# A change to a kernel

A Trainium2 kernel in raw Bass. Each change is traced through the code before it is run; then its result is given, and at the end why.

## The inputs

From the reference program:

~~~python
D_MODEL = 1024
BATCH = 1
SEQ = 256
DEPTH = 1
N_META = 16
D_MIX = 2 * D_MODEL
EPS = 1e-6
HG_WIDTH = D_MIX // 2
HG_DK = 128
HG_HEADS = HG_WIDTH // 128
HG_DV = HG_WIDTH // HG_HEADS
HG_KEY = HG_HEADS * HG_DK
HG_CHUNK = 16
M2_WIDTH = D_MIX - HG_WIDTH
M2_HEADDIM = 64
M2_HEADS = M2_WIDTH // M2_HEADDIM
M2_STATE = 128
M2_GROUPS = 2
M2_HPG = M2_HEADS // M2_GROUPS
M2_GN = M2_GROUPS * M2_STATE
M2_XBC = M2_WIDTH + 2 * M2_GN
M2_CONV = 4
M2_CHUNK = 64
DT_MIN = 1e-3
DT_MAX = 1e-1
D_FF = 2816
FFN_CONV = 3
PROJ_SIZES = (HG_KEY, HG_KEY, HG_WIDTH, HG_WIDTH, M2_WIDTH, M2_XBC, M2_HEADS)
D_PROJ = sum(PROJ_SIZES)
PROJ_SPLITS = tuple(int(v) for v in np.cumsum(PROJ_SIZES)[:-1])
HEAD_DIM = 64
N_ATT_HEADS = 6
N_KV_GROUPS = 2
ATT_WIDTH = N_ATT_HEADS * HEAD_DIM
KV_WIDTH = N_KV_GROUPS * HEAD_DIM
N_IDX_HEADS = 8
IDX_DIM = 32
TOPK_MAX = 256
Q_BLOCK = 128
CONV_CHANNELS = 384
SHORT_CONV_K = 3
N_CROSS_HEADS = 4
CROSS_WIDTH = N_CROSS_HEADS * HEAD_DIM
MEM_LEN = 256
def setup_inputs(seed=0):
    out = dict(first_inputs(seed))
    for name, value in second_inputs(seed + 1).items():
        if name != "x":
            out[name + "_2"] = value
    return out
def setup_inputs(seed=0):
    import zlib
    import numpy as np
    out = dict(_drawn_inputs(seed))
    spreads = {}
    factors = {'hg_lb_logits': 6.203,
     'ffn_conv_b': 2.864,
     'b_gate_2': 8.0,
     'g_mem_2': 8.0,
     'g_ffn_2': 4.085,
     'g_final_2': 2.729}
    for name, (base, spread) in spreads.items():
        noise = np.random.default_rng([zlib.crc32(name.encode()), seed]).standard_normal(out[name].shape)
        drawn = base * np.exp(spread * noise) if base else spread * noise
        out[name] = jnp.asarray(drawn.astype(out[name].dtype))
    for name, factor in factors.items():
        out[name] = (out[name] * factor).astype(out[name].dtype)
    return out
~~~

## The kernel

This version passes the check below. Parts that the changes do not touch are left out, as marked.

~~~python
from contextlib import ExitStack
from dataclasses import dataclass
import numpy as np
P = 128
D = 1024
KD = D // P
META, SEQ = 16, 256
T1 = META + SEQ
T2 = SEQ
SKIP = META - 2
T1F = T1 - SKIP
FF = 2816
MF = FF // P
HEADS = 8
CHUNK = 16
NCH = T1 // CHUNK
WIN = 2 * CHUNK
M2H = 16
EPS = 1e-6
TOPK = 64
IDX_HEADS = 8
ROT_A, ROT_I = 8, 4
THETA = 500000.0
FILL = -3.0e38
TAKEN = -3.4e38
PENALTY = -1.0e30
NB = T2 // P
C_Q, C_F, C_I, C_G, C_Z, C_X, C_B, C_C, C_DT = 0, 1024, 2048, 3072, 4096, 5120, 6144, 6400, 6656
C2_Q, C2_K, C2_V, C2_QI, C2_KI, C2_WI, C2_BG, C2_CG, C2_U, C2_QC, C2_GATE = (
    0, 384, 512, 640, 896, 928, 936, 1320, 1704, 2088, 2344)
VEC_PARTS = [("norm1", 8), ("hg_norm", 8), ("m2_conv", 48), ("m2_conv_b", 12), ("m2_norm", 8), ("m2_d", 8),
             ("norm2", 8), ("final1", 8), ("f1_conv", 132), ("f1_conv_b", 44), ("lb", 16), ("b_gate", 24),
             ("short", 9), ("g_mix", 8), ("g_mem", 8), ("g_ffn", 8), ("f2_conv", 132), ("g_final", 8)]
VEC, NVEC = {}, 0
# ... lines 35 to 37 left out
CON_PARTS = [("ident", P), ("ones", T1), ("reset", 2 * T1), ("eps", 1),
             ("rot_a", P), ("rot_i", P), ("cos_a", T2), ("sin_a", T2), ("cos_i", T2), ("sin_i", T2)]
CON, NCON = {}, 0
# ... lines 41 to 44 left out
NRAW, NSPLIT, SLAB = 4, 3, 2048
NSQ = 3
STAT = 7
BLOCKS = [(0, T1, P), (T1, T1 - P, P), (2 * T1 - P, T1 - 2 * P, T1 - 2 * P)]
# ... lines 49 to 84 left out
def columns(w, c, n, k0=0, nk=KD):
    return w[k0 * P:(k0 + nk) * P, c:c + n].rearrange("(k p) n -> p k n", p=P)
def make_slabs(A):
    slabs = []
    def add(w, col, tiles, x, tokens, nk=KD, wk0=0, first=True, last=True):
        width = sum(m for _, _, m in tiles)
        c0, parts = 0, []
        for kind, arg, m in tiles:
            parts.append((kind, arg, c0, m))
            c0 += m
        slabs.append(Slab(len(slabs), nk, width, [(0, width, columns(w, col, width, wk0, nk), 0, P)],
                          x, tokens, parts, first, last))
    def pieces(tiles, x="g"):
        c0, ps, parts = 0, [], []
        for kind, arg, m, cols in tiles:
            for off, w, col in cols:
                ps.append((c0 + off, w, columns(A["w_in_2"], col, w), 0, P))
            parts.append((kind, arg, c0, m))
            c0 += m
        slabs.append(Slab(len(slabs), KD, c0, ps, x, T2, parts))
    add(A["w_in"], C_DT, [("dt", 0, M2H)], "n1", T1)
    for p in range(4):
        for kind, col in (("f", C_F), ("q", C_Q), ("v", C_I), ("g", C_G)):
# ... lines 108 to 110 left out
    for kind, q in (("z", 0), ("z", 1), ("x", 0), ("x", 1), ("a", 0), ("z", 2), ("x", 2), ("a", 1), ("z", 3),
                    ("x", 3), ("a", 2), ("a", 3)):
# ... lines 113 to 125 left out
            def q_tile(r):
                return "q2", r, P, [(0, 64, C2_Q + 64 * r), (64, 64, C2_Q + 64 * (3 + r))]
# ... lines 128 to 154 left out
        for q in range(4):
            for k0, nk in ((0, 8), (8, 8), (16, 6)):
                add(A[down], 256 * q, [("down%d" % tag, 2 * q + i, P) for i in range(2)], "act%d.%d" % (tag, k0), T2,
                    nk=nk, wk0=k0, first=k0 == 0, last=k0 == 16)
    return slabs
def low_engine(n, half):
    return "vector" if n < 35 else "pool"
def plan(slabs):
    order, made = [], set()
    def put(*stage):
        order.append(stage)
        made.add(stage)
    background, held_back = [], []
    def later(stage, ticks=4):
        held_back.append([ticks, stage])
    def flush():
        while held_back:
            put(*held_back.pop(0)[1])
    def advance():
        for g in list(background):
            if next(g, "end") == "end":
                background.remove(g)
    def tick(steps):
        for h in list(held_back):
            h[0] -= 1
            if h[0] <= 0:
                held_back.remove(h)
                put(*h[1])
        for _ in range(steps):
            advance()
    def finish(*gens):
        for g in gens:
            while g in background:
                tick(1)
    primed, ran, turn = [0, 0], [0], [0]
    main_banks = [0, 1, 2]
    open_banks, on_bank, bank_of = {}, {}, {}
# ... lines 192 to 236 left out
    def norm_tile(name, k, parts=True, ticks=3):
        if parts:
            put("part", name, k)
        put("square", name, k)
        if k == (3 if name in ("s0", "s1") else KD - 1):
            later(("sum", name), ticks)
    def norm_finish(name):
        if ("sum", name) not in made:
            flush()
        put("fin", name)
    def after_xbc(m):
        for step in ("taps", "tanh", "out"):
            yield
            put("xbc_" + step, m)
        pads.remove(m)
    def after_z(m):
        yield
        put("z_silu", m)
    def after_ffn(tag, kind, m):
        yield
        put("f_taps", tag, kind, m)
        yield
        if kind == "gate":
            put("f_silu", tag, m)
            return
        put("f_mul", tag, m)
        yield
        put("f_high", tag, m)
        yield
        put("f_low", tag, m)
    pads, ropes = [], {}
    def read(n, i, kind, arg):
        if kind == "xbc":
            while len(pads) == 2:
                advance()
            pads.append(arg)
        if kind in ("q2", "qi", "k", "ki") and len(ropes) >= 4 and ropes[len(ropes) - 4] not in made:
            flush()
        put("read", n, i)
        made.add((kind, arg))
        if kind == "xbc":
            background.append(after_xbc(arg))
        elif kind == "z":
            background.append(after_z(arg))
        elif kind == "ob":
            norm_tile("n2", arg)
        elif kind[:-1] in ("gate", "val"):
            background.append(after_ffn(int(kind[-1]), kind[:-1], arg))
        elif kind == "down1":
            norm_tile("f", arg, parts=False)
        elif kind == "down2":
            norm_tile("o", arg, parts=False)
        elif kind == "wo":
            norm_tile("h", arg)
        elif kind in ("q2", "qi", "k", "ki"):
            ropes[len(ropes)] = ("rotate", kind, arg)
            later(("rotate", kind, arg), 7)
        elif kind == "wi":
            later(("turn_wi",))
        elif kind == "v2":
            later(("turn_v",), 7)
        elif kind == "vm" and arg == 1:
            later(("turn_vm",), 10)
# ... lines 300 to 319 left out
    def q_silu(p):
        yield
        put("q_tanh", p)
        yield
        put("q_silu", p)
# ... lines 325 to 366 left out
    def hg_pair(p):
        for j in range(2):
            yield from hg_head(2 * p + j)
    def hg_parts():
        while ("head_norm", HEADS - 1) not in made:
            yield
        for h in range(HEADS):
            put("mixA", h)
            yield
# ... lines 376 to 395 left out
    def m2_scores():
        while ("head_norm", HEADS - 1) not in made:
            yield
        for g in range(2):
            while ("xbc_out", 8 + g) not in made or ("xbc_out", 10 + g) not in made:
                yield
            for _ in range(2):
                yield
            put("cb", g)
            yield
    def m2_heads():
        def ready(h):
            m = h // 2
            return ("xbc_out", m) in made and ("cb", m // 4) in made and ("z_silu", m) in made
# ... lines 410 to 456 left out
    def mem_norm():
        for k in range(KD):
            norm_tile("m", k, ticks=12)
            for _ in range(5):
                yield
        while ("sum", "m") not in made:
            yield
        norm_finish("m")
    def between():
        norm_finish("f")
        put("final1", 0)
        for k in range(KD):
            if k + 1 < KD:
                put("final1", k + 1)
            norm_tile("g", k, ticks=50)
            yield
# ... lines 473 to 490 left out
    def attend(*units):
        active, waiting, since = [], list(units), 4
        while active or waiting:
            if waiting and since >= 4:
                active.append(waiting.pop(0))
                since = 0
            for u in list(active):
                if next(u, "end") == "end":
                    active.remove(u)
            since += 1
            yield
# ... lines 502 to 553 left out
    for kind, q in (("x", 0), ("x", 1), ("a", 0), ("z", 2), ("x", 2), ("a", 1), ("z", 3), ("x", 3), ("a", 2), ("a", 3)):
        while kind in "zx" and q >= 2 and ("m_gate", 2 * q - 3) not in made:
# ... lines 556 to 596 left out
        kind, at = stage[0], stage[1:]
# ... lines 598 to 648 left out
    def __init__(self, engine):
        self.e, self.passed = engine, {}
    def wait_ge(self, sem, value):
        if value > self.passed.get(sem.name, 0):
            self.e.wait_ge(sem, value)
            self.passed[sem.name] = value
def build_program(nc, A, out):
    from concourse import mybir
    F, R, I32 = mybir.dt.float32, mybir.dt.float32r, mybir.dt.int32
    ALU, ACT, AX = mybir.AluOpType, mybir.ActivationFunctionType, mybir.AxisListType
    MUL, ADD, SUB, MAX, MIN = ALU.mult, ALU.add, ALU.subtract, ALU.max, ALU.min
    ctx = ExitStack()
    with ctx:
        top = [(nc.sbuf_base + 63) // 64 * 64]
        LIMIT = nc.sbuf_top - 64
        def place(name, shape, dt, cursor):
            t = nc.alloc_sbuf_tensor_at(name, list(shape), dt, offset=cursor[0])
            cursor[0] += (int(np.prod(shape[1:])) * 4 + 63) // 64 * 64
            assert cursor[0] <= LIMIT, (name, cursor[0], LIMIT)
            return t
        def keep(name, shape, dt=F):
            return place(name, shape, dt, top)
# ... lines 671 to 677 left out
        H = keep("H", [P, KD, T1])
        XH, XL = keep("XH", [P, KD, T1], R), keep("XL", [P, KD, T1], R)
        SQ = keep("SQ", [P, NSQ, T1])
        ACC = keep("ACC", [P, T1])
# ... lines 682 to 684 left out
        conv_half = keep("conv_half", [P, 60])
        phase = top[0]
        def con_(name, w, rows=P):
            return con[0:rows, CON[name]:CON[name] + w]
        def vcol(name, i):
            return vec[:, VEC[name] + i:VEC[name] + i + 1]
# ... lines 691 to 694 left out
        banks = [ctx.enter_context(nc.psum_tensor(f"bank{i}", [P, 512], F)) for i in range(8)]
        cur = [phase]
# ... lines 697 to 701 left out
        kinv, kend, v_ = (place(n, [P, 2 * WP], F, cur) for n in ("hg_kinv", "hg_kend", "hg_v"))
# ... lines 703 to 708 left out
        score = [place(f"hg_score{i}", [P, T1], F, cur) for i in range(2)]
        state = place("hg_state", [P, NCH // 2, P], F, cur)
        hg_end = cur[0]
        cur = [after_outputs]
        MAH, MAL = place("MAH", [P, 8, T1], R, cur), place("MAL", [P, 8, T1], R, cur)
        MBH, MBL = place("MBH", [P, 8, T1], R, cur), place("MBL", [P, 8, T1], R, cur)
        Z_ = place("m2_Z", [P, 4, T1], F, cur)
        cur = [max(cur[0], hg_end)]
        zth = place("m2_zth", [P, T1], F, cur)
        mpad = place("m2_pad", [P, 2, T1 + 3], F, cur)
        mcv = place("m2_cv", [P, 2, T1], F, cur)
        mth = place("m2_th", [P, 2, T1], F, cur)
        BC = place("m2_BC", [P, 4, T1], F, cur)
        CBW = T1 + 144 + 16
        CBT = place("m2_CBT", [P, 2, CBW], F, cur)
        dtT = place("m2_dtT", [P, 3 * M2H], F, cur)
        nacT = place("m2_nacT", [P, 3 * M2H], F, cur)
        DT = [place(f"m2_dt{i}", [M2H, T1], F, cur) for i in range(4)]
        ac_mid = place("m2_ac_mid", [M2H, T1], R, cur)
        ac_parts, pick = place("m2_ac_parts", [80, T1], R, cur), place("m2_pick", [80, M2H], R, cur)
        over = [phase]
        SEG = [place(f"m2_SEG{i}", [P, CBW], F, c) for i, c in enumerate((over, cur))]
        MT = [place(f"m2_MT{i}", [P, CBW], F, c) for i, c in enumerate((over, cur))]
        XTOK = place("m2_XTOK", [P, 3 * P], F, over)
        X_ = place("m2_X", [P, 4, T1], F, over)
        Y_ = place("m2_Y", [P, 4, T1], F, over)
        rg = place("m2_rg", [P, T1], F, over)
        assert over[0] <= after_outputs
        cur = [phase]
        AH, AL = place("AH", [P, MF, T2], R, cur), place("AL", [P, MF, T2], R, cur)
        fcv = place("ff_cv", [P, 4, T2], F, cur)
        MEMR = place("MEMR", [P, KD, T2], F, cur)
        MEMH, MEML = place("MEMH", [P, KD, T2], R, cur), place("MEML", [P, KD, T2], R, cur)
        mem_rstd = place("mem_rstd", [P, T2], F, cur)
        MACC = place("mem_acc", [P, T2], F, cur)
        MSQ = place("mem_sq", [P, T2], F, cur)
        cur = [phase]
# ... lines 746 to 764 left out
        PT = place("PT", [P, 2, 4 * P], F, cur)
        CG = place("CG", [P, 3, T2], F, cur)
# ... lines 767 to 770 left out
        YAH, YAL = place("YAH", [P, 3, T2], R, cur), place("YAL", [P, 3, T2], R, cur)
        YCH, YCL = place("YCH", [P, 3, T2], R, cur), place("YCL", [P, 3, T2], R, cur)
        YMH, YML = place("YMH", [P, 2, T2], R, cur), place("YML", [P, 2, T2], R, cur)
        G2 = place("G2", [P, 24, T2], F, cur)
        cur = [phase]
        MG = place("MG", [P, KD, T2], F, cur)
        MGH, MGL = place("MGH", [P, KD, T2], R, cur), place("MGL", [P, KD, T2], R, cur)
        assert cur[0] <= temps_end
        def con2_(name, w):
            return con2[:, CON[name] - NCON1:CON[name] - NCON1 + w]
        slabs = make_slabs(A)
        order, bank_of = plan(slabs)
# ... lines 783 to 788 left out
        S = {name: ctx.enter_context(nc.semaphore(name)) for name in total}
        L = {name: ctx.enter_context(nc.semaphore("landed_" + name))
             for name in ("vec", "h0", "h1", "con", "mask", "heads", "mem", "con2", "out", *("raw%d" % i for i in range(NRAW)))}
        S["lb_v"], S["lb_a"], S["zeros"] = (ctx.enter_context(nc.semaphore(n)) for n in ("lb_v", "lb_a", "zeros"))
        def at(name, *stage, back=0):
            return S[name], value[(name, *stage)] - back
        tile_of = {t[:2]: (s.n, i) for s in slabs for i, t in enumerate(s.tiles) if s.last}
# ... lines 796 to 800 left out
        xbc_turn = {a: i for i, (_, a) in enumerate([t[:2] for s in slabs for t in s.tiles if t[0] == "xbc"])}
        xbc_nth = {i: a for a, i in xbc_turn.items()}
# ... lines 803 to 808 left out
        def evicted(kind, arg):
            return at("evict", "read", *tile_of[kind, arg])
        def lowered(n, half):
            return at("low_" + low_engine(n, half), "low", n, half)
        def tile_done(n, i):
            return at("tile", "mm", n, i, slabs[n].nk - 1)
        def view(t, s):
            return t[:, 0:s.nk * s.width].rearrange("p (k n) -> p k n", k=s.nk)
        def half_of(s, half):
            middle, end = (s.nk + 1) // 2 * s.width, s.nk * s.width
            return slice(0, middle) if half == 0 else slice(middle, end)
        OPERANDS = {"n1": (XH, XL, 0), "mixA": (MAH, MAL, SKIP), "mixB": (MBH, MBL, SKIP), "n2": (XH, XL, 0),
# ... lines 821 to 840 left out
        NORMS = {"n1": (T1, "norm1", ACC, D, rstd, STAT, None), "s0": (T1, None, ACC, 4 * P, rg, STAT, "n1"),
# ... lines 842 to 845 left out
        def norm_source(name, k):
            if name == "n1":
                return H[:, k, :]
            if name == "n2":
                return H[:, k, SKIP:]
            if name == "m":
                return MEMR[:, k, :]
            if name[0] == "s":
                return Y_[:, k, :]
            return H2[k]
        def norm_ready(name, k):
            if name == "n1":
                return L["h%d" % (k // 4)], 16
            if name == "m":
                return L["mem"], 16
            if name == "g":
                return at("final1", "final1", k)
            if name[0] == "s":
                return at("m_mul", "m_gate", 4 * int(name[1]) + k)
            return evicted({"n2": "ob", "f": "down1", "h": "wo", "o": "down2"}[name], k)
        def norm_last(name):
            return 3 if name[0] == "s" else KD - 1
        def adder(name):
            return "add_g" if name == "g" else "add_m" if name == "m" else "add_v"
        IN_BANKS = {"n2": (4, 5), "f": (4, STAT), "h": (4, STAT), "o": (4, STAT), "m": (5, 6)}
        def square_to(name, k):
            T, acc = NORMS[name][0], NORMS[name][2]
            if k == 0:
                return acc[:, 0:T]
            if name in IN_BANKS and k < KD - 1:
                return banks[IN_BANKS[name][k % 2]][:, 0:T]
            return MSQ[:, 0:T] if name == "m" else SQ[:, k % NSQ, 0:T]
        def square_free(name, k):
            ring = 2 if name in IN_BANKS else NSQ
            if k - ring >= 1 and not (name in IN_BANKS and k == KD - 1):
                return at(adder(name), "square", name, k - ring)
            before = NORMS[name][6]
            return at("sum", "sum", before) if before else None
        def hg_half(t, j):
            return t[:, j * T1:(j + 1) * T1]
        def chunks(t):
            return t.rearrange("p (c s) -> p c s", s=CHUNK)
        def padded(t):
            return t.rearrange("p (c s) -> p c s", s=WIN)[:, :, 0:CHUNK]
        def head_parts(h):
            p, j = divmod(h, 2)
            return p, j, kend[:, j * WP:(j + 1) * WP], v_[:, j * WP:(j + 1) * WP], qdec[p % 2][:, j * T1:(j + 1) * T1]
        def seg_halves(t):
            return t[:, 0:416], t[0:16, 416:432]
        def conv_at(kind, m):
            g, col = int(kind[-1]), m + (MF if kind[:-1] == "val" else 0)
            return g, col, "f%d_conv" % g
        def conv_shift(g, k):
            if g == 1:
                return slice(0, T2), slice(T1F - T2 - 2 + k, T1F - 2 + k)
            return slice(2 - k, T2), slice(0, T2 - 2 + k)
        def ffn_bank(g, what, m):
            return banks[bank_of[tile_of["%s%d" % (what, g), m]]]
        def bank_free(n, i):
            kind, arg = slabs[n].tiles[i][:2]
            if kind[:-1] == "gate":
                return at("f_av", "f_mul", int(kind[-1]), arg)
            if kind[:-1] == "val":
                return at("f_l", "f_low", int(kind[-1]), arg)
            if kind in ("mg1", "mg2"):
                return at("mg_v" if kind == "mg1" else "mg_l", "read", n, i)
            return at("evict", "read", n, i)
        def rope_to(kind, arg):
            return kiT[:] if kind == "ki" else kT[:] if kind == "k" else (qiT if kind == "qi" else qT)[:, arg, :]
        def unit_parts(kind, r, e, n):
            half = slice(64 * e, 64 * e + 64)
            if kind == "s":
                return half, qT[half, r, n * P:(n + 1) * P], kT[half, 0:(n + 1) * P], (n + 1) * P
            return half, qcT[half, r, n * P:(n + 1) * P], kmT[half, r, :], T2
        MUL_HALF = 0.5
# ... lines 921 to 943 left out
        def tensor_program(engine):
            pe = Engine(engine)
            def mm(o, lhsT, rhs, start, stop):
                return engine.matmul(o, lhsT, rhs, start=start, stop=stop, skip_group_check=True)
            stat_free = None
            for stage in order:
# ... lines 950 to 1066 left out
                elif kind == "head_sum":
                    pe.wait_ge(*at("head_a", "head_end", a[0]))
                    mm(banks[STAT][:, 0:T1], ones[:, 0:P], SQ[:, a[0] % NSQ, 0:T1], True, True).then_inc(S["head_sum"])
                elif kind == "cb":
                    g = a[0]
                    pe.wait_ge(*at("xout", "xbc_out", 8 + g))
                    pe.wait_ge(*at("xout", "xbc_out", 10 + g))
                    if g == 0:
                        pe.wait_ge(*at("mean_a", "head_mean", HEADS - 1, back=1))
                    else:
                        pe.wait_ge(*at("cb_v", "cb", 0))
                    for jt, (c0, w, rows) in enumerate(BLOCKS):
                        ins = mm(banks[STAT][0:rows, c0:c0 + w], BC[:, g, jt * P:jt * P + rows], BC[:, 2 + g, jt * P:jt * P + w],
                                 jt == 0, True)
                    ins.then_inc(S["cb_p"])
                elif kind == "m_spread":
                    h = a[0]
                    pe.wait_ge(*at("dt_v", "dt", 6))
                    if h:
                        pe.wait_ge(*at("m_seg", "m_seg", h - 1))
                    else:
                        pe.wait_ge(*at("head_v", "head_out", HEADS - 1, 3))
                    pe.wait_ge(*at("dt_a", "dt", 8))
                    pe.wait_ge(*at("dt_v", "dt", 8))
                    mm(banks[4][:, 0:T1], pick[:, h:h + 1].to_broadcast([80, P]), ac_parts[:], True, True
                       ).then_inc(S["m_spread"])
                elif kind == "m_xturn":
                    m = a[0]
                    pe.wait_ge(*at("xout", "xbc_out", m))
                    if m:
                        pe.wait_ge(*at("m_xcopy", "m_xcopy", m - 1))
# ... lines 1098 to 1100 left out
                elif kind == "m_out":
                    h = a[0]
                    e, M = h % 2, MT[h % 2]
                    pe.wait_ge(*at("m_decay", "m_decay", h))
                    pe.wait_ge(*at("m_xcopy", "m_xcopy", h // 2))
                    if h >= 2:
                        pe.wait_ge(*at("m_gate", "m_gate", h // 2 - 1))
                    for jt, (c0, w, rows) in enumerate(BLOCKS):
                        ins = mm(banks[5][64 * e:64 * e + 64, jt * P:T1], XTOK[0:rows, jt * P + 64 * e:jt * P + 64 * e + 64],
# ... lines 1110 to 1194 left out
        def scalar_program(engine):
            act = Engine(engine)
            def fn(o, i, func, scale=1.0, bias=0.0):
                return engine.activation(o, i, func, bias=bias, scale=scale)
# ... lines 1199 to 1204 left out
            for stage in order:
# ... lines 1206 to 1230 left out
                elif kind == "fin":
                    T, _, _, n, factor, b, _ = NORMS[a[0]]
                    act.wait_ge(*at("sum", "sum", a[0]))
                    act.wait_ge(L["con"], 16)
                    fn(lnv[:, 0:T], banks[b][:, 0:T], ACT.Ln, scale=1.0 / n, bias=eps).then_inc(S["fin"])
                    act.wait_ge(*at("fin", "fin", a[0], back=1))
                    if a[0] == "s1":
# ... lines 1238 to 1240 left out
                        act.wait_ge(*at("evict", "read", last_of[x], len(slabs[last_of[x]].tiles) - 1))
                    elif a[0] == "g":
                        act.wait_ge(*at("final1", "final1", KD - 1))
                    fn(factor[:, 0:T], lnv[:, 0:T], ACT.Exp, scale=-0.5).then_inc(S["fin"])
                elif kind == "read":
                    n, i = a
                    what, arg = slabs[n].tiles[i][:2]
                    if what == "xbc":
                        j = xbc_turn[arg] % 2
                        act.wait_ge(*at("evict", *stage))
                        act.wait_ge(S["lb_v"], 8)
                        if xbc_turn[arg] >= 2:
                            act.wait_ge(*at("xout", "xbc_out", xbc_nth[xbc_turn[arg] - 2]))
                        fn(mcv[:, j, :], mpad[:, j, 3:3 + T1], ACT.Identity, scale=conv_half[:, 36 + arg:37 + arg],
                           bias=conv_half[:, 48 + arg:49 + arg]).then_inc(S["xcv"])
                    elif what[:-1] in ("gate", "val"):
                        g, col, conv = conv_at(what, arg)
                        u = ffn_turn[what, arg]
                        act.wait_ge(*at("evict", *stage))
                        if u >= 4:
# ... lines 1261 to 1263 left out
                        if g == 1:
                            fn(o, i_, ACT.Identity, scale=w, bias=vcol("f1_conv_b", col)).then_inc(S["f_cv"])
                        else:
                            fn(o, i_, ACT.Copy, scale=w).then_inc(S["f_cv"])
                    elif what == "u":
                        act.wait_ge(*at("u_v", *stage, back=2))
                        fn(ccv[:, arg, :], cpad[:, 2:], ACT.Copy, scale=vcol("short", 6 + arg)).then_inc(S["u_a"])
                    elif what == "bg":
                        act.wait_ge(*at("bg_v", *stage))
# ... lines 1273 to 1350 left out
                elif kind == "head_root":
                    h = a[0]
                    r, before = SQ[:, h % NSQ, :], SQ[:, (h - 1) % NSQ, :]
                    act.wait_ge(*at("mean_a", "head_mean", h))
                    fn(before, before, ACT.Exp, scale=-0.5).then_inc(S["mean_a"])
                    fn(r, r, ACT.Exp, scale=-0.5).then_inc(S["mean_a"])
                elif kind == "mixA":
                    h = a[0]
                    act.wait_ge(*at("norm_v", "head_norm", HEADS - 1))
                    act.wait_ge(*at("head_p", "head_out", HEADS - 1, 6))
                    fn(MAH[:, h, :], O_all[:, h, :], ACT.Copy).then_inc(S["mix_ah"])
                elif kind == "xbc_tanh":
                    j = xbc_turn[a[0]] % 2
                    act.wait_ge(*at("xtap", "xbc_taps", a[0]))
                    fn(mth[:, j, :], mcv[:, j, :], ACT.Tanh).then_inc(S["xth"])
                elif kind == "z_silu":
                    m = a[0]
                    act.wait_ge(*evicted("z", m))
                    if m:
                        act.wait_ge(*at("zout", "z_silu", m - 1))
                    fn(zth[:], Z_[:, m % 4, :], ACT.Tanh).then_inc(S["zth"])
                elif kind == "dt" and a[0] == 0:
                    x, e, s_, d = DT
                    act.wait_ge(*at("dt_v", *stage))
                    fn(e[:], x[:], ACT.Abs).then_inc(S["dt_a"])
                    act.wait_ge(*at("dt_a", *stage, back=1))
                    fn(e[:], e[:], ACT.Exp, scale=-1.0).then_inc(S["dt_a"])
                elif kind == "dt" and a[0] == 4:
                    act.wait_ge(L["heads"], 16)
                    fn(heads16[:, 2:3], heads16[:, 1:2], ACT.Exp).then_inc(S["dt_a"])
                elif kind == "dt" and a[0] == 7:
                    act.wait_ge(*at("dt_v", "dt", 4))
                    act.wait_ge(S["zeros"], 9)
                    act.wait_ge(L["con"], 16)
                    fn(ac_parts[0:M2H, :], DT[1][:], ACT.Copy).then_inc(S["dt_a"])
                    for r in (0, 32, 64):
                        fn(pick[r:r + M2H, :], con[r:r + M2H, CON["ident"] + r:CON["ident"] + r + M2H], ACT.Copy
                           ).then_inc(S["dt_a"])
                    act.wait_ge(*at("dt_v", *stage))
                    fn(ac_mid[:], DT[2][:], ACT.Copy).then_inc(S["dt_a"])
                elif kind == "dt" and a[0] == 8:
                    act.wait_ge(*at("dt_a", "dt", 7))
                    fn(ac_parts[32:32 + M2H, :], ac_mid[:].bitcast(F), ACT.Copy).then_inc(S["dt_a"])
                elif kind == "m_xcopy":
                    m = a[0]
# ... lines 1396 to 1400 left out
                elif kind == "m_exp":
                    h = a[0]
                    act.wait_ge(*at("m_seg", "m_seg", h))
                    for part in seg_halves(SEG[h % 2]):
                        fn(part, part, ACT.Exp).then_inc(S["m_exp"])
# ... lines 1406 to 1457 left out
        def vector_program(engine):
            v = Engine(engine)
            def tt(o, x, y, op):
                return engine.tensor_tensor(o, x, y, op)
            def ts(o, x, s1, op0, s2=None, op1=None):
                return engine.tensor_scalar(o, x, s1, None, op0) if op1 is None else engine.tensor_scalar(o, x, s1, s2, op0, op1)
            def stt(o, x, s1, y, op0, op1):
                return engine.scalar_tensor_tensor(out=o, in0=x, scalar=s1, in1=y, op0=op0, op1=op1)
# ... lines 1466 to 1481 left out
            for stage in order:
# ... lines 1483 to 1582 left out
                elif kind == "head_out" and a[1] < 4:
                    h, T = a
                    for c in range(2):
# ... lines 1586 to 1591 left out
                            engine.tensor_copy(state[:, 0, :], u).then_inc(S["head_v"])
                        else:
# ... lines 1594 to 1596 left out
                            stt(state[:, n, :], state[:, n - 1, :], small[:, 16 + 8 * (h % 2) + n:17 + 8 * (h % 2) + n], u,
                                MUL, ADD).then_inc(S["head_v"])
                elif kind == "head_norm":
                    n = a[0]
                    v.wait_ge(*at("mean_a", "head_root", n | 1, back=1 - n % 2))
                    v.wait_ge(*at("head_a", "head_end", n, back=1))
                    stt(O_all[:, n, :], O_all[:, n, :], vcol("hg_norm", n), SQ[:, n % NSQ, :], MUL, MUL).then_inc(S["norm_v"])
                    v.wait_ge(*at("norm_v", *stage, back=1))
                    v.wait_ge(*at("gout", "g_silu", n))
# ... lines 1606 to 1610 left out
                elif kind == "xbc_taps":
                    m = a[0]
                    j = xbc_turn[m] % 2
                    v.wait_ge(*at("xcv", "read", *tile_of["xbc", m]))
                    for k in range(3):
                        if k:
                            v.wait_ge(*at("xtap", *stage, back=3 - k))
                        stt(mcv[:, j, :], mpad[:, j, k:k + T1], conv_half[:, 12 * k + m:12 * k + m + 1], mcv[:, j, :], MUL, ADD
                            ).then_inc(S["xtap"])
                elif kind == "xbc_out":
                    m = a[0]
                    j = xbc_turn[m] % 2
                    v.wait_ge(*at("xth", "xbc_tanh", m))
                    if 4 <= m < 8:
                        v.wait_ge(*at("m_gate", "m_gate", m - 4))
                    dest = BC[:, m - 8, :] if m >= 8 else X_[:, m % 4, :]
                    stt(dest, mth[:, j, :], 1.0, mcv[:, j, :], ADD, MUL).then_inc(S["xout"])
                elif kind == "z_silu":
                    Z = Z_[:, a[0] % 4, :]
                    v.wait_ge(*at("zth", *stage))
                    stt(Z, zth[:], 1.0, Z, ADD, MUL).then_inc(S["zout"])
                elif kind == "dt":
                    dt_step(v, a[0], tt, ts, stt)
                elif kind == "cb":
                    g = a[0]
                    v.wait_ge(*at("cb_p", *stage))
                    for to, part in zip(seg_halves(CBT[:, g, :]), seg_halves(banks[STAT])):
                        engine.tensor_copy(to, part).then_inc(S["cb_v"])
                elif kind == "m_seg":
                    h = a[0]
                    v.wait_ge(*at("m_spread", "m_spread", h))
                    v.wait_ge(*at("dt_v", "dt", 6))
                    if h >= 2:
                        v.wait_ge(*at("m_decay", "m_decay", h - 2))
                    for jt, (c0, w, rows) in enumerate(BLOCKS):
                        ts(SEG[h % 2][0:rows, c0:c0 + w], banks[4][0:rows, jt * P:T1],
                           nacT[0:rows, 16 * jt + h:16 * jt + h + 1], ADD, 0.0, MIN).then_inc(S["m_seg"])
                elif kind == "m_decay":
                    h = a[0]
                    g, M = h // 8, MT[h % 2]
                    v.wait_ge(*at("m_exp", "m_exp", h))
                    v.wait_ge(*at("cb_g", "cb", g))
                    if h >= 2:
                        v.wait_ge(*at("m_out", "m_out", h - 2))
                    for jt, (c0, w, rows) in enumerate(BLOCKS):
                        stt(M[0:rows, c0:c0 + w], SEG[h % 2][0:rows, c0:c0 + w], dtT[0:rows, 16 * jt + h:16 * jt + h + 1],
                            CBT[0:rows, g, c0:c0 + w], MUL, MUL).then_inc(S["m_decay"])
                elif kind == "m_gate":
                    m = a[0]
                    v.wait_ge(*at("m_out", "m_out", 2 * m + 1))
                    if m >= 4:
                        v.wait_ge(*at("mix_bl", "mixB", m - 4))
                    stt(Y_[:, m % 4, :], X_[:, m % 4, :], vcol("m2_d", m), banks[5][:, 0:T1], MUL, ADD).then_inc(S["m_gate"])
                elif kind == "mixB":
                    k = a[0]
                    Y = Y_[:, k % 4, :]
# ... lines 1667 to 1768 left out
        def dt_step(v, step, tt, ts, stt):
            engine = v.e
            x, e, s_, d = DT
            if step == 0:
                v.wait_ge(*evicted("dt", 0))
                v.wait_ge(L["heads"], 16)
                ts(x[:], x[:], heads16[:, 0:1], ADD).then_inc(S["dt_v"])
            elif step == 1:
                v.wait_ge(*at("dt_a", "dt", 0))
                ts(s_[:], e[:], 2.0, ADD).then_inc(S["dt_v"])
                v.wait_ge(*at("dt_v", "dt", 1, back=2))
                engine.reciprocal(s_[:], s_[:]).then_inc(S["dt_v"])
                v.wait_ge(*at("dt_v", "dt", 1, back=1))
                tt(s_[:], s_[:], e[:], MUL).then_inc(S["dt_v"])
            elif step == 2:
                v.wait_ge(*at("dt_v", "dt", 1))
                tt(e[:], s_[:], s_[:], MUL).then_inc(S["dt_v"])
            elif step == 3:
                terms = 9
                v.wait_ge(*at("dt_v", "dt", 2))
                ts(d[:], e[:], 2.0 / (2 * terms + 1), MUL).then_inc(S["dt_v"])
                for n in range(terms - 1, 0, -1):
                    v.wait_ge(*at("dt_v", "dt", 3, back=n))
                    stt(d[:], d[:], 2.0 / (2 * n + 1), e[:], ADD, MUL).then_inc(S["dt_v"])
            elif step == 4:
                v.wait_ge(*at("dt_v", "dt", 3))
                stt(d[:], d[:], 2.0, s_[:], ADD, MUL).then_inc(S["dt_v"])
                v.wait_ge(*at("dt_v", "dt", 4, back=4))
                stt(d[:], x[:], 0.0, d[:], MAX, ADD).then_inc(S["dt_v"])
                v.wait_ge(*at("dt_a", "dt", 4))
                ts(heads16[:, 3:4], heads16[:, 2:3], -1.0, MUL).then_inc(S["dt_v"])
                v.wait_ge(*at("dt_v", "dt", 4, back=2))
                ts(x[:], d[:], heads16[:, 3:4], MUL).then_inc(S["dt_v"])
                v.wait_ge(*at("dt_v", "dt", 4, back=1))
                v.wait_ge(L["con"], 16)
                engine.tensor_tensor_scan(e[:], con_("ones", T1, M2H), x[:], 0.0, MUL, ADD).then_inc(S["dt_v"])
            elif step == 6:
                v.wait_ge(*at("dt_p", "dt", 5))
                for c0, rows in ((0, P), (32, 16)):
                    w = 32 if c0 == 0 else 16
                    ts(dtT[0:rows, c0:c0 + w], banks[STAT][0:rows, c0:c0 + w], 1.0, MUL).then_inc(S["dt_v"])
                    ts(nacT[0:rows, c0:c0 + w], banks[STAT][0:rows, 48 + c0:48 + c0 + w], -1.0, MUL).then_inc(S["dt_v"])
            elif step == 7:
                v.wait_ge(*at("dt_a", "dt", 7, back=4))
                tt(s_[:], e[:], ac_parts[0:M2H, :].bitcast(F), SUB).then_inc(S["dt_v"])
            elif step == 8:
                v.wait_ge(*at("dt_a", "dt", 7))
                v.wait_ge(S["zeros"], 9)
                tt(ac_parts[64:64 + M2H, :], s_[:], ac_mid[:].bitcast(F), SUB).then_inc(S["dt_v"])
        def read(v, stage, tt, ts, stt):
            n, i = stage[1:]
            s = slabs[n]
            kind, arg = s.tiles[i][:2]
            m, T = s.tiles[i][3], s.tokens
# ... lines 1823 to 1828 left out
            if kind == "dt":
                tt(DT[0][:], bank, factor, MUL).then_inc(S["evict"])
            elif kind == "f":
                p, j = divmod(arg, 2)
                if p:
                    v.wait_ge(*at("gate_x", "gates", p - 1, 6, back=1))
                tt(hg_half(f_, j), bank, factor, MUL).then_inc(S["evict"])
            elif kind == "q":
                p, j = divmod(arg, 2)
                if p:
                    v.wait_ge(*at("gate_v", "gates", p - 1, 5, back=1))
                stt(hg_half(q_, j), bank, 0.5, factor, MUL, MUL).then_inc(S["evict"])
            elif kind == "v":
                v.wait_ge(S["zeros"], 3)
                if arg >= 2:
                    v.wait_ge(*at("head_p", "head_scores", arg - 2))
                tt(padded(v_[:, arg % 2 * WP:(arg % 2 + 1) * WP]), chunks(bank), chunks(factor), MUL).then_inc(S["evict"])
            elif kind == "g":
                stt(G_all[:, arg, :], bank, 0.5, factor, MUL, MUL).then_inc(S["evict"])
            elif kind == "xbc":
                j = xbc_turn[arg] % 2
                v.wait_ge(S["zeros"], 7)
                if xbc_turn[arg] >= 2:
                    v.wait_ge(*at("xout", "xbc_out", xbc_nth[xbc_turn[arg] - 2]))
                tt(mpad[:, j, 3:3 + T1], bank, factor, MUL).then_inc(S["evict"])
            elif kind == "z":
                if arg >= 4:
                    v.wait_ge(*at("m_mul", "m_gate", arg - 4))
                stt(Z_[:, arg % 4, :], bank, 0.5, factor, MUL, MUL).then_inc(S["evict"])
            elif kind in ("oa", "ob"):
                if kind == "ob":
                    v.wait_ge(*evicted("oa", arg))
                tt(H[:, arg, SKIP:], bank, H[:, arg, SKIP:], ADD).then_inc(S["evict"])
            elif kind[:-1] in ("gate", "val"):
                tt(bank, bank, factor, MUL).then_inc(S["evict"])
            elif kind in ("down1", "down2", "wo"):
                tt(H2[arg], bank, H2[arg], ADD).then_inc(S["evict"])
            elif kind == "km":
                tt(kmT[:, arg, :], bank, factor, MUL).then_inc(S["evict"])
            elif kind == "vm":
                tt(vT[:, arg, :], bank, factor, MUL).then_inc(S["evict"])
            elif kind in ("qi", "ki", "q2", "k"):
                rope_read(v, kind, arg, bank, factor, tt)
            elif kind == "wi":
                tt(wi[:], bank, factor, MUL).then_inc(S["evict"])
            elif kind == "v2":
                v.wait_ge(*at("vt_a", "turn_vm"))
                tt(vT[:, 0, :], bank, factor, MUL).then_inc(S["evict"])
            elif kind == "cg":
                tt(CG[:, arg, :], bank, factor, MUL).then_inc(S["evict"])
# ... lines 1879 to 1906 left out
            elif kind in ("mg1", "mg2"):
# ... lines 1908 to 1912 left out
                    v.wait_ge(*at("evict", "read", *tile_of["mg0", arg]))
                    tt(MG[:, arg, :], bank, MG[:, arg, :], ADD).then_inc(S["mg_v"])
                else:
                    v.wait_ge(*at("mg_v", "read", *tile_of["mg1", arg]))
                    tt(bank, bank, MG[:, arg, :], ADD).then_inc(S["mg_v"])
                    v.wait_ge(*at("mg_h", *stage))
                    stt(MGL[:, arg, 0:T2], bank, MUL_HALF, MGH[:, arg, 0:T2].bitcast(F), MUL, SUB).then_inc(S["mg_l"])
        def rope_read(v, kind, arg, bank, factor, tt):
            turn = rope_turn[kind, arg]
            if turn >= 4:
                v.wait_ge(*at("rot_v", "rotate", *rope_nth[turn - 4]))
            tt(rraw[:, turn % 4, :], bank, factor, MUL).then_inc(S["evict"])
        def gpsimd_program(engine):
            pool = Engine(engine)
            for stage in order:
                kind, a = stage[0], stage[1:]
                if kind == "square" and a[0] == "n1":
                    k = a[1]
                    pool.wait_ge(*norm_ready("n1", k))
                    if k >= 1 + NSQ:
                        pool.wait_ge(*square_free("n1", k))
                    engine.tensor_tensor(square_to("n1", k), H[:, k, :], H[:, k, :], MUL).then_inc(S["square_g"])
                elif kind == "split" and a == (2, 0):
                    for t in (kinv[:], kend[:], v_[:], score[0][:], score[1][:], mpad[:, 0, 0:3], mpad[:, 1, 0:3],
                                  ac_parts[:].bitcast(F), pick[:].bitcast(F)):
                        engine.memset(t, 0.0).then_inc(S["zeros"])
                elif kind == "low" and low_engine(*a) == "pool":
                    n, half = a
                    c = half_of(slabs[n], half)
                    pool.wait_ge(*at("high", "split", n, half))
                    engine.tensor_tensor(w_low[n % NSPLIT][:, c], raw[n % NRAW][:, c], w_high[n % NSPLIT][:, c].bitcast(F), SUB
                                         ).then_inc(S["low_pool"])
                elif kind == "square" and a[0] == "g":
                    k = a[1]
                    if 0 < k < KD - 1:
                        pool.wait_ge(*at("square_a", *stage))
                        if k > 1:
                            pool.wait_ge(*at("add_g", "square", "g", k - 1))
                        engine.tensor_tensor(ACC[:, 0:T2], ACC[:, 0:T2], square_to("g", k), ADD).then_inc(S["add_g"])
                elif kind == "cb":
                    g = a[0]
                    pool.wait_ge(*at("cb_v", *stage))
                    for c0, w, rows in BLOCKS:
                        dg = CBT[0:rows, g, c0:c0 + rows]
# ... lines 1957 to 1962 left out
                    engine.tensor_tensor(Y_[:, m % 4, :], Y_[:, m % 4, :], Z_[:, m % 4, :], MUL).then_inc(S["m_mul"])
# ... lines 1964 to 1982 left out
def kernel(**inputs):
# ... lines 1984 to 1987 left out
    def rows(x):
        return np.reshape(x, (-1, P)).T
# ... lines 1990 to 2006 left out
    for n, v in laid.items():
        v = np.ascontiguousarray(v)
        arrays[f"in_{n}"] = v
        aps[n] = nc.dram_tensor(f"in_{n}", v.shape, mybir.dt.from_np(v.dtype), kind="ExternalInput").ap()
    out = nc.dram_tensor("out_T", (D, T2), mybir.dt.float32, kind="ExternalOutput").ap()
# ... lines 2012 to 2015 left out
~~~

## The check

Each version is built for the chip and then run in the instruction-level simulator with its race detector on. The run must end, and the outputs must be finite and agree with the reference within bounds. A version can fail by a data race, a semaphore race, a deadlock, NaN or inf, wrong values, a read of memory that it has not written, or a refusal by the build. The simulator fills memory that was never written with NaN and refuses most reads of bytes that still belong to an earlier tile.

## Change 1, to the kernel above

~~~diff
--- before.py
+++ after.py
@@ -158,7 +158,7 @@
                     nk=nk, wk0=k0, first=k0 == 0, last=k0 == 16)
     return slabs
 def low_engine(n, half):
-    return "vector" if n < 35 else "pool"
+    return "vector" if n < 19 else "pool"
 def plan(slabs):
     order, made = [], set()
     def put(*stage):
@@ -715,7 +715,6 @@
         Z_ = place("m2_Z", [P, 4, T1], F, cur)
         cur = [max(cur[0], hg_end)]
         zth = place("m2_zth", [P, T1], F, cur)
-        mpad = place("m2_pad", [P, 2, T1 + 3], F, cur)
         mcv = place("m2_cv", [P, 2, T1], F, cur)
         mth = place("m2_th", [P, 2, T1], F, cur)
         BC = place("m2_BC", [P, 4, T1], F, cur)
@@ -727,7 +726,7 @@
         ac_mid = place("m2_ac_mid", [M2H, T1], R, cur)
         ac_parts, pick = place("m2_ac_parts", [80, T1], R, cur), place("m2_pick", [80, M2H], R, cur)
         over = [phase]
-        SEG = [place(f"m2_SEG{i}", [P, CBW], F, c) for i, c in enumerate((over, cur))]
+        SEG = [banks[4], banks[6]]
         MT = [place(f"m2_MT{i}", [P, CBW], F, c) for i, c in enumerate((over, cur))]
         XTOK = place("m2_XTOK", [P, 3 * P], F, over)
         X_ = place("m2_X", [P, 4, T1], F, over)
@@ -907,6 +906,10 @@
                 return at("f_av", "f_mul", int(kind[-1]), arg)
             if kind[:-1] == "val":
                 return at("f_l", "f_low", int(kind[-1]), arg)
+            if kind == "xbc":
+                return at("xtap", "xbc_taps", arg)
+            if kind == "z":
+                return at("zout", "z_silu", arg)
             if kind in ("mg1", "mg2"):
                 return at("mg_v" if kind == "mg1" else "mg_l", "read", n, i)
             return at("evict", "read", n, i)
@@ -1082,13 +1085,15 @@
                 elif kind == "m_spread":
                     h = a[0]
                     pe.wait_ge(*at("dt_v", "dt", 6))
-                    if h:
-                        pe.wait_ge(*at("m_seg", "m_seg", h - 1))
+                    if h >= 2:
+                        pe.wait_ge(*at("m_decay", "m_decay", h - 2))
+                    elif h:
+                        pe.wait_ge(*at("head_v", "head_mask", HEADS - 1, back=3))
                     else:
                         pe.wait_ge(*at("head_v", "head_out", HEADS - 1, 3))
                     pe.wait_ge(*at("dt_a", "dt", 8))
                     pe.wait_ge(*at("dt_v", "dt", 8))
-                    mm(banks[4][:, 0:T1], pick[:, h:h + 1].to_broadcast([80, P]), ac_parts[:], True, True
+                    mm(SEG[h % 2][:, 0:T1], pick[:, h:h + 1].to_broadcast([80, P]), ac_parts[:], True, True
                        ).then_inc(S["m_spread"])
                 elif kind == "m_xturn":
                     m = a[0]
@@ -1251,7 +1256,7 @@
                         act.wait_ge(S["lb_v"], 8)
                         if xbc_turn[arg] >= 2:
                             act.wait_ge(*at("xout", "xbc_out", xbc_nth[xbc_turn[arg] - 2]))
-                        fn(mcv[:, j, :], mpad[:, j, 3:3 + T1], ACT.Identity, scale=conv_half[:, 36 + arg:37 + arg],
+                        fn(mcv[:, j, :], banks[bank_of[n, i]][:, 0:T1], ACT.Identity, scale=conv_half[:, 36 + arg:37 + arg],
                            bias=conv_half[:, 48 + arg:49 + arg]).then_inc(S["xcv"])
                     elif what[:-1] in ("gate", "val"):
                         g, col, conv = conv_at(what, arg)
@@ -1368,7 +1373,7 @@
                     act.wait_ge(*evicted("z", m))
                     if m:
                         act.wait_ge(*at("zout", "z_silu", m - 1))
-                    fn(zth[:], Z_[:, m % 4, :], ACT.Tanh).then_inc(S["zth"])
+                    fn(zth[:], banks[bank_of[tile_of["z", m]]][:, 0:T1], ACT.Tanh).then_inc(S["zth"])
                 elif kind == "dt" and a[0] == 0:
                     x, e, s_, d = DT
                     act.wait_ge(*at("dt_v", *stage))
@@ -1380,7 +1385,7 @@
                     fn(heads16[:, 2:3], heads16[:, 1:2], ACT.Exp).then_inc(S["dt_a"])
                 elif kind == "dt" and a[0] == 7:
                     act.wait_ge(*at("dt_v", "dt", 4))
-                    act.wait_ge(S["zeros"], 9)
+                    act.wait_ge(S["zeros"], 7)
                     act.wait_ge(L["con"], 16)
                     fn(ac_parts[0:M2H, :], DT[1][:], ACT.Copy).then_inc(S["dt_a"])
                     for r in (0, 32, 64):
@@ -1615,8 +1620,9 @@
                     for k in range(3):
                         if k:
                             v.wait_ge(*at("xtap", *stage, back=3 - k))
-                        stt(mcv[:, j, :], mpad[:, j, k:k + T1], conv_half[:, 12 * k + m:12 * k + m + 1], mcv[:, j, :], MUL, ADD
-                            ).then_inc(S["xtap"])
+                        to, of = slice(3 - k, T1), slice(0, T1 - 3 + k)
+                        stt(mcv[:, j, to], banks[bank_of[tile_of["xbc", m]]][:, of], conv_half[:, 12 * k + m:12 * k + m + 1],
+                            mcv[:, j, to], MUL, ADD).then_inc(S["xtap"])
                 elif kind == "xbc_out":
                     m = a[0]
                     j = xbc_turn[m] % 2
@@ -1626,9 +1632,11 @@
                     dest = BC[:, m - 8, :] if m >= 8 else X_[:, m % 4, :]
                     stt(dest, mth[:, j, :], 1.0, mcv[:, j, :], ADD, MUL).then_inc(S["xout"])
                 elif kind == "z_silu":
-                    Z = Z_[:, a[0] % 4, :]
                     v.wait_ge(*at("zth", *stage))
-                    stt(Z, zth[:], 1.0, Z, ADD, MUL).then_inc(S["zout"])
+                    if a[0] >= 4:
+                        v.wait_ge(*at("m_mul", "m_gate", a[0] - 4))
+                    stt(Z_[:, a[0] % 4, :], zth[:], 1.0, banks[bank_of[tile_of["z", a[0]]]][:, 0:T1], ADD, MUL
+                        ).then_inc(S["zout"])
                 elif kind == "dt":
                     dt_step(v, a[0], tt, ts, stt)
                 elif kind == "cb":
@@ -1640,10 +1648,10 @@
                     h = a[0]
                     v.wait_ge(*at("m_spread", "m_spread", h))
                     v.wait_ge(*at("dt_v", "dt", 6))
-                    if h >= 2:
-                        v.wait_ge(*at("m_decay", "m_decay", h - 2))
-                    for jt, (c0, w, rows) in enumerate(BLOCKS):
-                        ts(SEG[h % 2][0:rows, c0:c0 + w], banks[4][0:rows, jt * P:T1],
+                    for jt, (c0, w, rows) in reversed(list(enumerate(BLOCKS))):
+                        if jt == 0:
+                            v.wait_ge(*at("m_seg", "m_seg", h, back=1))
+                        ts(SEG[h % 2][0:rows, c0:c0 + w], SEG[h % 2][0:rows, jt * P:T1],
                            nacT[0:rows, 16 * jt + h:16 * jt + h + 1], ADD, 0.0, MIN).then_inc(S["m_seg"])
                 elif kind == "m_decay":
                     h = a[0]
@@ -1813,7 +1821,7 @@
                 tt(s_[:], e[:], ac_parts[0:M2H, :].bitcast(F), SUB).then_inc(S["dt_v"])
             elif step == 8:
                 v.wait_ge(*at("dt_a", "dt", 7))
-                v.wait_ge(S["zeros"], 9)
+                v.wait_ge(S["zeros"], 7)
                 tt(ac_parts[64:64 + M2H, :], s_[:], ac_mid[:].bitcast(F), SUB).then_inc(S["dt_v"])
         def read(v, stage, tt, ts, stt):
             n, i = stage[1:]
@@ -1846,15 +1854,9 @@
             elif kind == "g":
                 stt(G_all[:, arg, :], bank, 0.5, factor, MUL, MUL).then_inc(S["evict"])
             elif kind == "xbc":
-                j = xbc_turn[arg] % 2
-                v.wait_ge(S["zeros"], 7)
-                if xbc_turn[arg] >= 2:
-                    v.wait_ge(*at("xout", "xbc_out", xbc_nth[xbc_turn[arg] - 2]))
-                tt(mpad[:, j, 3:3 + T1], bank, factor, MUL).then_inc(S["evict"])
+                tt(bank, bank, factor, MUL).then_inc(S["evict"])
             elif kind == "z":
-                if arg >= 4:
-                    v.wait_ge(*at("m_mul", "m_gate", arg - 4))
-                stt(Z_[:, arg % 4, :], bank, 0.5, factor, MUL, MUL).then_inc(S["evict"])
+                stt(bank, bank, 0.5, factor, MUL, MUL).then_inc(S["evict"])
             elif kind in ("oa", "ob"):
                 if kind == "ob":
                     v.wait_ge(*evicted("oa", arg))
@@ -1933,7 +1935,7 @@
                         pool.wait_ge(*square_free("n1", k))
                     engine.tensor_tensor(square_to("n1", k), H[:, k, :], H[:, k, :], MUL).then_inc(S["square_g"])
                 elif kind == "split" and a == (2, 0):
-                    for t in (kinv[:], kend[:], v_[:], score[0][:], score[1][:], mpad[:, 0, 0:3], mpad[:, 1, 0:3],
+                    for t in (kinv[:], kend[:], v_[:], score[0][:], score[1][:],
                                   ac_parts[:].bitcast(F), pick[:].bitcast(F)):
                         engine.memset(t, 0.0).then_inc(S["zeros"])
                 elif kind == "low" and low_engine(*a) == "pool":
~~~

### Trace

1. Hunks in the diff's order.
   - `low_engine`: slabs 19 to 34 move from "vector" to "pool", so `low_vector` becomes `low_pool`.
   - `mpad` goes (2·275·4 = 2200 bytes, padded to 2240).
   - `SEG` becomes `[banks[4], banks[6]]`. One 1728-byte buffer leaves `over` and one leaves `cur`.
   - `bank_free`: xbc is freed by `xtap`, z by `zout`.
   - `m_spread`: new waits, target `SEG[h % 2]`.
   - ACT xbc `read`, the taps, `z_silu` on ACT and DVE: their source is the PSUM bank.
   - `zeros` 9 to 7, two memsets gone.
   - `m_seg`: in place, reversed.
   - `read` of xbc and z: in place in the bank.

2. `zeros`: the list is now kinv, kend, v_, score0, score1, ac_parts, pick, which is 7 increments. Both dt waits ask for 7, which means pick is done. The v wait of 3 still means v_. The removed xbc wait of 7 guarded only the mpad pads.

3. Does the tap arithmetic hold? Old: `mpad[:, j, k:k+T1]` with x at offset 3, so output t gets x[t+k-3]. New: k=0 writes 3:272 from 0:269; k=1 writes 2:272 from 0:270; k=2 writes 1:272 from 0:271. The values are the same, and the omitted leading columns added zero. ACT first writes all 272 columns of mcv with tap 3. The waits `back=3 - k` give 1 and then 2 increments, so each tap follows the previous one. Operands are one PSUM and one SBUF tensor, which is legal.

4. xbc bank lifetime. DVE scales the bank and increments `evict`; ACT waits `evict`, reads it and increments `xcv`; DVE taps wait `xcv`; PE takes the bank after all three `xtap`. No two engines hold the bank together. The Trainium skill's PSUM page makes same-bank access by two engines an error, and this chain excludes it. The dropped `xout` wait in DVE's read protected mpad only; ACT keeps its own `xbc_out` wait for mcv slot j.

5. z. `stt(bank, bank, 0.5, factor)`, then ACT tanh after `evicted("z", m)`, then DVE `(zth+1)*bank` into Z_ after `zth`. The `m_mul` wait for m-4 moves to the new writer of Z_. For z 4 it waits `m_gate` 0, and the plan's `("m_gate", 2 * q - 3) not in made` loop delays q=2 until `m_gate` 1 is in the order. For z 7, q=3 gives `m_gate` 3, which is the one needed. PE frees the bank on `zout`, the last read.

6. Can the later bank release deadlock PE? `after_xbc` puts taps on its second advance and `after_z` puts `z_silu` likewise, while main_banks has three banks. A stop needs a DVE or ACT stage ahead of the taps that depends on PE work behind the blocked matmul. The bank selection lines are left out, so this cannot be fully closed. The printed generators put the release soon after the read, and gate and val already use the same kind of release, even later.

7. `m_seg` by hand. BLOCKS = (0,272,128), (272,144,128), (416,16,16). Reversed: jt 2 reads rows 0:16, columns 256:272 and writes 416:432. jt 1 reads 128:272 and writes 272:416. jt 0 waits `back=1`, so the first two increments are in, then rewrites 0:272 on itself. jt 2 and jt 1 have disjoint reads and writes, and 432 columns fit in 512. Only jt 0 destroys the source, and its wait closes that.

8. `m_exp` and `m_decay`. ACT waits all of `m_seg` h and covers 0:416 plus rows 0:16 of 416:432, all written. DVE then waits `m_exp` h; its `stt` has SEG in PSUM and CBT in SBUF, one PSUM tensor. Scalar dtT lies in SBUF. `seg_halves` was already applied to a bank.

9. `m_spread` ownership. h=2 waits `m_decay` 0 before overwriting bank 4; h=3 waits `m_decay` 1 for bank 6; h=15 waits 13. `m_decay` h follows both `m_seg` and `m_exp`, so all earlier users are done. Every such matmul has start True, so DVE-written data does not seed it. The later columns are rewritten by `m_seg` each time.

10. Is bank 6 still owned by the earlier head work when h=1 starts? The `back=3` on `head_mask` leaves out that stage's last three increments. But PE handled h=0 before it, waiting `head_out` 7,3 on the same `head_v`, which is later. Readers on ACT: PE passed `cb`, which waits `mean_a` for the last head; that follows `head_sum`, which waits `head_a` of `head_end`. So head outputs are read by then. The bank of `m_xturn` lies in left-out lines and is not guessed.

11. Later users of banks 4 and 6. Norm n2 squares into bank 4 after an `ob` read, which needs all of mixB and so the last `m_gate`. Norm m squares into bank 6 after MEMR lands. Its matching DMA wait is left out; MEMR at phase+49152 lies beyond AH, AL and fcv (45056+4096) and is unmoved, so its dependency is not altered by this diff.

12. Could PE's new wait for `m_decay` h-2 close a cycle? Old DVE already held `m_seg` h behind `m_decay` h-2. `m_decay` h-2 needs `m_spread` h-2 and `m_out` h-4, both expected earlier on PE; m2_heads is partly left out.

13. Moved addresses. In `over`, MT0 is now 0:1728, XTOK 1728:3264, X_ 3264:7616, Y_ 7616:11968, rg ending 13056. All shift downward, so the assertion is easier. X_ now lies over lower bytes of the earlier head data; MT, XTOK and Y_ are written after an `xbc_out`. The cursor from `max(cur[0], hg_end)` still starts zth past the head buffers, so mcv and the memset ac_parts gain no head alias.

14. `low_engine`. `lowered` takes its semaphore from the same function, and the pool branch waits `split` of that half before writing w_low. Operands are SBUF on Pool, legal. Stages keep one common order, so moving 16 slabs adds no backward dependency in the printed lines.

15. Weighing. No certain fault appears. The riskiest new access is jt 0 of `m_seg` overwriting its source, closed by `at("m_seg", "m_seg", h, back=1)`; next is reuse of bank 6, closed by `m_decay` h-2 and PE's earlier waits. The residual risk is bank 6 or a bank release in unseen plan lines. The forecast is a pass.

Verdict before the run: it passes the check (chance of passing: 81 in 100).

### Result

The version passed the check. It also gave the right result on a Trainium2 chip.

## Why change 1 passed

A near version failed with a data race:

~~~text
RaceCondition: Single-core race (core 0)
WRITE(bank4) without proper synchronization with prior op READ(bank4) which is DVE instruction #342, but this WRITE is only synchronized with DVE instructions through #339.
Prior Instruction I-11300 : DVE TensorScalarPtr wait:S[dt_v]>=23 out=[dt.float32@bank4_set+416:[[512, 16], [1, 16]]] in=[dt.float32@bank4_set+256:[[512, 16], [1, 16]], dt.float32@m2_nacT_105_set+32:[[48, 16], [1, 1]], 0] op0=AluOpType.add reverse0=False op1=AluOpType.min reverse1=False apply_transpose=False is_tensor_scalar_addr=False is_scalar_tensor_tensor=False is_tensor_tensor_scan=False negate_second_output=False  update:S[m_seg]++1
[cut]
~~~

From that version to this one:

~~~diff
--- before.py
+++ after.py
@@ -1650,4 +1650,6 @@
                     v.wait_ge(*at("dt_v", "dt", 6))
                     for jt, (c0, w, rows) in reversed(list(enumerate(BLOCKS))):
+                        if jt == 0:
+                            v.wait_ge(*at("m_seg", "m_seg", h, back=1))
                         ts(SEG[h % 2][0:rows, c0:c0 + w], SEG[h % 2][0:rows, jt * P:T1],
                            nacT[0:rows, 16 * jt + h:16 * jt + h + 1], ADD, 0.0, MIN).then_inc(S["m_seg"])
~~~

The change makes `SEG = [banks[4], banks[6]]` and runs `m_seg` in place: PE writes the spread into columns 0:272, and DVE reads and overwrites that bank. The easiest break is among the three DVE instructions. `jt` 2 reads 256:272 on 16 rows, `jt` 1 reads 128:272, and `jt` 0 overwrites 0:272. Reversed order puts the overwrite last, and `v.wait_ge(*at("m_seg", "m_seg", h, back=1))` makes it wait for the first two increments.

The near version lacks only that wait. Its prior instruction I-11300 reads bank4+256 and writes bank4+416 on 16 rows with nacT+32, which is `jt` 2 of head 0 (16·2+0). The message does not name the later write; likely it is `jt` 0 of the same head.

The rule comes from the message: on one engine, issue order did not count as synchronization between a read and a later write. The Trainium skill measures stale same-engine read-after-write on VectorE, but states no such measurement for this write-after-read, so harm on a chip without the wait is not shown here.

In the old kernel, SEG was an SBUF buffer apart from bank 4, so no such overlap existed. Reuse by PE two heads later is closed by `at("m_decay", "m_decay", h - 2)`.

The trace in hindsight. The forecast was right. Step 7 decided it: it named `jt` 0 as the only overwrite of the source and quoted the wait that closes it, the same lines that separate the near version from this one. 

Steps 6, 10, 11, 12, 13 and 14 rest partly on left-out lines: bank choice in `plan`, the head stages, the DMA wait for MEMR, `m2_heads`, the earlier data under X_, and the split stages. For this program the passing run settles the doubts about a stop on bank release, bank 6 being owned too early, and the moved `over` addresses, though not which unseen line closes each.

To carry over. When a multi-instruction step is turned in place on a PSUM bank, list which later instruction overwrites columns that an earlier one still reads, and require a wait or an explicit drain there even on one engine.
